# A change to a kernel

A Trainium2 kernel in Tile for eight cores. Each change is traced through the code before it is run; then its result is given, and at the end why.

## The inputs

From the reference program:

~~~python
D_MODEL = 1024
BATCH = 1
SEQ = 256
DEPTH = 2
GRID_W = 64
CTX_LEN = 256
D_CONV = D_MODEL // 4
CONV_K = 3
D_GMLP = D_MODEL // 4
GMLP_GROUPS = 4
GMLP_CHUNK = 128
HEAD_DIM = 64
N_HEADS = D_MODEL // 128
N_KV_HEADS = N_HEADS // 4
Q_PER_KV = N_HEADS // N_KV_HEADS
WINDOW = 128
ATT_BLOCK = 128
ROPE_BASE = 10000.0
N_BRANCH = 3
D_FF_DENSE = ((8 * D_MODEL // 3) + 255) // 256 * 256
N_EXPERTS = 8
TOP_K = 2
D_FF_EXPERT = 7 * D_MODEL // 2
N_DENSE = (DEPTH + 1) // 2
N_MOE = DEPTH // 2
EPS = 1e-6
NEG_INF = -1e30
OFF_CONV = 0
OFF_GMLP = OFF_CONV + 3 * D_CONV
OFF_Q = OFF_GMLP + 2 * D_GMLP
OFF_K = OFF_Q + N_HEADS * HEAD_DIM
OFF_V = OFF_K + N_KV_HEADS * HEAD_DIM
OFF_GATE = OFF_V + N_KV_HEADS * HEAD_DIM
D_IN = OFF_GATE + N_BRANCH * D_MODEL
KV_W = N_KV_HEADS * HEAD_DIM
kernel_name = "hybrid_parallel_conv_gmlp_swa_moe_dit"
_drawn_inputs = setup_float32
def setup_float32(seed: int = 0) -> dict:
    key = jax.random.key(0)
    ks = jax.random.split(key, 24)
    f32 = jnp.float32
    def nrm(k, shape, scale):
        return jax.random.normal(k, shape, f32) * scale
    D = D_MODEL
    return {
        "x": nrm(ks[0], (BATCH, SEQ, D), 1.0),
        "c": nrm(ks[1], (BATCH, D), 1.0),
        "ctx": nrm(ks[2], (BATCH, CTX_LEN, D), 1.0),
        "c_ctx": nrm(ks[3], (D,), 1.0),
        "w_mod": nrm(ks[4], (DEPTH, D, 6 * D), 0.5 * D ** -0.5),
        "b_mod": nrm(ks[5], (DEPTH, 6 * D), 0.01),
        "norm1_g": 1.0 + nrm(ks[6], (DEPTH, D), 0.05),
        "norm2_g": 1.0 + nrm(ks[7], (DEPTH, D), 0.05),
        "w_in": nrm(ks[8], (DEPTH, D, D_IN), D ** -0.5),
        "conv_w": nrm(ks[9], (DEPTH, CONV_K, D_CONV), CONV_K ** -0.5),
        "gmlp_ws": nrm(ks[10], (DEPTH, GMLP_GROUPS, GMLP_CHUNK, GMLP_CHUNK), GMLP_CHUNK ** -0.5),
        "gmlp_b": 1.0 + nrm(ks[11], (DEPTH, GMLP_GROUPS, GMLP_CHUNK), 0.05),
        "attn_sink": nrm(ks[12], (DEPTH, N_HEADS), 0.5),
        "w_br_conv": nrm(ks[13], (DEPTH, D_CONV, D), D_CONV ** -0.5),
        "w_br_gmlp": nrm(ks[14], (DEPTH, D_GMLP, D), D_GMLP ** -0.5),
        "w_br_attn": nrm(ks[15], (DEPTH, N_HEADS * HEAD_DIM, D), (N_HEADS * HEAD_DIM) ** -0.5),
        "w_out": nrm(ks[16], (DEPTH, D, D), D ** -0.5),
        "ffn_w_gu": nrm(ks[17], (N_DENSE, D, 2 * D_FF_DENSE), D ** -0.5),
        "ffn_w_d": nrm(ks[18], (N_DENSE, D_FF_DENSE, D), D_FF_DENSE ** -0.5),
        "moe_router": nrm(ks[19], (N_MOE, D, N_EXPERTS), D ** -0.5),
        "moe_w_gu": nrm(ks[20], (N_MOE, N_EXPERTS, D, 2 * D_FF_EXPERT), D ** -0.5),
        "moe_w_d": nrm(ks[21], (N_MOE, N_EXPERTS, D_FF_EXPERT, D), D_FF_EXPERT ** -0.5),
        "final_norm_g": 1.0 + nrm(ks[22], (D,), 0.05),
    }
def setup_float32(seed=0):
    import zlib
    import numpy as np
    out = dict(_drawn_inputs(seed))
    spreads = {}
    factors = {'ctx': 11.53, 'gmlp_b': 4.459, 'attn_sink': 50.546}
    for name, (base, spread) in spreads.items():
        noise = np.random.default_rng([zlib.crc32(name.encode()), seed]).standard_normal(out[name].shape)
        drawn = base * np.exp(spread * noise) if base else spread * noise
        out[name] = __import__('jax').numpy.asarray(drawn.astype(out[name].dtype))
    for name, factor in factors.items():
        out[name] = (out[name] * factor).astype(out[name].dtype)
    return out
def setup_inputs():
    return {k: jnp.asarray(v).astype(jnp.bfloat16) for k, v in setup_float32(0).items()}
~~~

## The kernel

This version passes the check below. Parts that the changes do not touch are left out, as marked.

~~~python
from contextlib import ExitStack
import numpy as np
from concourse import mybir
import concourse.bass as bass
from concourse.masks import make_identity
ALL = ("core_a", "core_b", "hbm")
BF = mybir.dt.bfloat16
F32 = mybir.dt.float32
U32 = mybir.dt.uint32
I32 = mybir.dt.int32
ALU = mybir.AluOpType
ACT = mybir.ActivationFunctionType
AX = mybir.AxisListType
G = [list(range(8))]
EPS = 1e-6
NSLOT = 14
NEG = -1e30
def input_shard_spec():
    return {
        "w_mod": (None, None, ALL),
        "b_mod": (None, ALL),
        "norm2_g": (None, ALL),
# ... lines 23 to 33 left out
def _tables():
# ... lines 35 to 46 left out
    return np.ascontiguousarray(tab.astype(np.float32))
def kernel(tc, ins, outs):
    nc = tc.nc
    with ExitStack() as es:
        _body(nc, tc, ins, outs, es)
def _body(nc, tc, ins, outs, es):
    P = es.enter_context(tc.tile_pool(name="const", bufs=1))
    PS = es.enter_context(tc.psum_pool(name="ps", bufs=1))
    def ptile(shape, dt, name):
        return P.tile(shape, dt, name=name)
    ex = ExitStack()
    E_ = ex.enter_context(tc.tile_pool(name="early", bufs=1))
    W = ex.enter_context(tc.tile_pool(name="work", bufs=2))
    def etile(shape, dt, name):
        return E_.tile(shape, dt, name=name)
    def mm():
        return PS.tile([128, 512], F32, name="mm", tag="mm", bufs=5)
    def tp():
        return PS.tile([128, 1024], BF, name="tp", tag="tp", bufs=2)
    def sm():
        return PS.tile([128, 512], F32, name="sm", tag="sm", bufs=1)
    V, S, T = nc.vector, nc.scalar, nc.tensor
# ... lines 69 to 75 left out
    wmod = [E_.tile([128, 8, 768], BF, name="wmod0", tag="big", bufs=2), None]
# ... lines 77 to 80 left out
    nc.scalar.dma_start(out=rows[28:36, :], in_=R8(ins["norm1_g"][0, :]))
    nc.sync.dma_start(out=xin[0][:], in_=xsrc[0].rearrange("(t p) d -> p t d", p=128))
    nc.sync.dma_start(out=wmod[0][:], in_=ins["w_mod"][0].rearrange("(k p) c -> p k c", p=128))
    pid = nc.sync.partition_id()
    pida = nc.scalar.partition_id()
    nc.scalar.dma_start(out=rows2[0:1, :], in_=ins["norm1_g"][1:2, bass.ds(pida * 128, 128)])
    nc.scalar.dma_start(out=rows2[1:3, :], in_=ins["norm2_g"][:, :])
    nc.scalar.dma_start(out=rows2[3:4, :], in_=ins["final_norm_g"].rearrange("(o p) -> o p", o=1))
    ident = ptile([128, 128], BF, "ident")
    make_identity(nc, ident[:])
# ... lines 91 to 101 left out
    tab = ptile([128, 2, 256], F32, "tab")
    win = ins["w_in"]
    kvh = pid // 4
    def kc(l, off, w):
        return win[l, :, bass.ds(off, w)].rearrange("(k p) c -> p k c", p=128)
    LW = [{}, {}]
    def pieces(out, l, off, w, step):
        for k in range(0, 8, step):
            nc.sync.dma_start(out=out[:, k:k + step], in_=win[l, k * 128:(k + step) * 128, bass.ds(off, w)].rearrange("(k p) c -> p k c", p=128))
    def load_first(l, step):
        d = LW[l]
        if l == 0:
            qk, rt, cu = [etile([128, 8, 128], BF, n)[:] for n in ("wqk0", "wrot0", "wcu0")]
        else:
            lb = P.tile([128, 3, 8, 128], BF, name="lb", tag="acts1")
            qk, rt, cu = lb[:, 0], lb[:, 1], lb[:, 2]
        vv = (etile if l == 0 else ptile)([128, 8, 96], BF, f"wvv{l}")
        pieces(qk[:, :, 0:64], l, pid * 64 + 1280, 64, step)
        pieces(qk[:, :, 64:128], l, kvh * 64 + 1792, 64, step)
        pieces(vv[:, :, 0:64], l, kvh * 64 + 1920, 64, step)
        pieces(vv[:, :, 64:96], l, pid * 32 + 1024, 32, step)
        if l == 0:
            nc.sync.dma_start(out=tab[:], in_=tabd[:])
        for j in range(4):
            pieces(cu[:, :, j * 32:j * 32 + 32], l, pid * 32 + 256 * j, 32, step)
        gw = ptile([128, 128], BF, f"gw{l}")
        nc.sync.dma_start(out=gw[:], in_=ins["gmlp_ws"][l, bass.ds(pid // 2, 1)].rearrange("o p q -> p (o q)"))
        gb = ptile([64, 128], BF, f"gb{l}")
        nc.sync.dma_start(out=gb[32:64, :], in_=ins["gmlp_b"][l, bass.ds(pid // 2, 1), :].to_broadcast([32, 128]))
        sk = ptile([128, 1], BF, f"sk{l}")
        nc.sync.dma_start(out=sk[:], in_=ins["attn_sink"][l:l + 1, 0:1].to_broadcast([128, 1]))
        cw = ptile([32, 3], BF, f"cw{l}")
        nc.sync.dma_start(out=cw[:], in_=ins["conv_w"][l].rearrange("k c -> c k"))
        d.update(qk=qk, rt=rt, cu=cu, vv=vv, gw=gw, gb=gb, sk=sk, cw=cw)
    def load_second(l):
        d = LW[l]
        ga = (etile([128, 8, 384], BF, f"wga{l}") if l == 0 else P.tile([128, 8, 384], BF, name="wga1", tag="acts0"))[:]
        for j in range(3):
            pieces(ga[:, :, j * 128:j * 128 + 128], l, pid * 128 + (2048 + 1024 * j), 128, 2)
        br = etile([128, 8, 128], BF, f"wbrn{l}")
        nc.sync.dma_start(out=br[:, 0:2, :], in_=ins["w_br_conv"][l].rearrange("(k p) c -> p k c", p=128))
        nc.sync.dma_start(out=br[:, 2:4, :], in_=ins["w_br_gmlp"][l].rearrange("(k p) c -> p k c", p=128))
        for k in range(0, 4, 2):
            nc.sync.dma_start(out=br[:, 4 + k:6 + k, :], in_=ins["w_br_attn"][l, k * 128:(k + 2) * 128].rearrange("(k p) c -> p k c", p=128))
        wo = (etile if l == 0 else ptile)([128, 8, 128], BF, f"wo{l}")
        for k in range(0, 8, 2):
            nc.sync.dma_start(out=wo[:, k:k + 2, :], in_=ins["w_out"][l, k * 128:(k + 2) * 128].rearrange("(k p) c -> p k c", p=128))
        d.update(ga=ga, br=br, wo=wo)
    def prep_first(l):
        d = LW[l]
        sv = d["qk"].rearrange("p k (b two i) -> p (k b) two i", two=2, i=16)
        dv = d["rt"].rearrange("p k (b two i) -> p (k b) two i", two=2, i=16)
        V.tensor_copy(dv[:, :, 0, :], sv[:, :, 1, :])
        V.tensor_copy(dv[:, :, 1, :], sv[:, :, 0, :])
        skn = ptile([128, 1], F32, f"skn{l}")
        V.tensor_scalar_mul(skn[:], d["sk"][:], -1.0)
        skp = ptile([128, 1], F32, f"skp{l}")
        V.tensor_copy(skp[:], d["sk"][:])
        cwf = ptile([32, 3], F32, f"cwf{l}")
        V.tensor_copy(cwf[:], d["cw"][:])
        pt = tp()
        T.transpose(pt[:, 0:128], d["gw"][:], ident[:])
        gwt = ptile([128, 128], BF, f"gwt{l}")
        V.tensor_copy(gwt[:], pt[:, 0:128])
        cwd = ptile([32, 3, 32], BF, f"cwd{l}")
        for j in range(3):
            V.tensor_scalar_mul(cwd[:, j, :], ident[0:32, 0:32], cwf[:, j:j + 1])
        d.update(skn=skn, skp=skp, cwd=cwd, gwt=gwt)
    def prep_second(l):
        br = LW[l]["br"]
        wb = (etile if l == 0 else ptile)([128, 8, 128], BF, f"wbr{l}")
        for half in range(2):
            pm = mm()
            for j in range(4):
                a = half * 4 + j
                o = pm[:, j * 128:(j + 1) * 128]
                if a < 4:
                    for c2 in range(2):
                        T.matmul(o[64 * c2:64 * c2 + 64, :], lhsT=i32[:, a % 2, :], rhs=br[:, (a // 2) * 2 + c2, :], start=True, stop=True)
                else:
                    for c4 in range(4):
                        T.matmul(o[32 * c4:32 * c4 + 32, :], lhsT=i64[:, a - 4, :], rhs=br[:, 4 + c4, :], start=True, stop=True, skip_group_check=True)
            S.copy(wb[:, half * 4:half * 4 + 4, :], pm[:].rearrange("p (a c) -> p a c", a=4))
        LW[l]["wb"] = wb
    load_first(0, 8)
    xo = []
    for s in range(2):
        t = etile([128, 2, 128], BF, f"xo{s}")
        nc.sync.dma_start(out=t[:], in_=xsrc[s][:, bass.ds(pid * 128, 128)].rearrange("(t p) d -> p t d", p=128))
        xo.append(t)
    load_second(0)
    bufs = {}
    phys = {n: ptile([128, 8, 256], BF, n) for n in ("bxA", "bxB", "bcA", "bcB")}
    for n, b in (("y00", "bxA"), ("mix00", "bxB"), ("xt10", "bxA"), ("red0", "bxB"), ("xt20", "bxA"), ("y10", "bxB"),
                 ("mix10", "bxA"), ("xt3", "bxB"), ("red3", "bxA"), ("xt4", "bxB"),
                 ("y01", "bcA"), ("mix01", "bcB"), ("xt11", "bcA"), ("red1", "bcB"), ("xt21", "bcA")):
        bufs[n] = phys[b]
    for n in ("m0", "m1", "gst0", "gst1"):
        bufs[n] = phys[n] = ptile([128, 8, 24 if n == "gst0" else 12], F32, n)
    for n in ("st10", "st11", "st20", "st21", "st3", "st4"):
        bufs[n] = phys[n] = ptile([128, 8, 2], F32, n)
    cc = es.enter_context(tc.collective(replica_groups=G, shared_outs=[b[:] for b in phys.values()], sems=len(bufs)))
    sems = dict(zip(bufs, cc.sems))
    def xch(name, src, **kw):
        inc = cc.remote_dma_broadcast_einops(bufs[name][:], src, remote_sem=sems[name], **kw)
        cc.wait_inc(sems[name], inc, acquire=[bufs[name][:]])
        return bufs[name]
    AG = dict(repeat="R p f -> S p R f")
    A2A = dict(rearrange="R p S f -> S p R f")
    def rsqrt(v, n, name, mid=()):
        mid = list(mid)
        hv = W.tile([128, n], F32, name=f"hv{name}", tag=f"rs_hv{n}")
        V.tensor_scalar_mul(hv[:], v, -0.5)
        t = W.tile([128, n], F32, name=f"rt{name}", tag=f"rs_t{n}")
# ... lines 216 to 218 left out
        def other():
            if mid:
                mid.pop(0)()
        for _ in range(2):
# ... lines 223 to 232 left out
    me = ptile([128, 2], F32, "me")
    nc.sync.dma_start(out=me[:], in_=eid[0:1, bass.ds((pid // 2) * 2, 2)].to_broadcast([128, 2]))
    iod = nc.inline_tensor(np.tile(np.arange(256, dtype=np.float32), (128, 1)))
    iota = ptile([128, 256], F32, "iota")
    nc.sync.dma_start(out=iota[:], in_=iod[:])
    tri = ptile([128, 128], BF, "tri")
    nc.gpsimd.memset(tri[:], 1.0)
# ... lines 240 to 248 left out
    ET = mybir.EngineType
    order = es.enter_context(ExitStack())
    order.enter_context(tc.manual_schedule(engines={ET.PE, ET.Activation, ET.DVE, ET.Pool}))
    sil = W.tile([16, 128], F32, name="sil")
# ... lines 253 to 261 left out
    M = [None, None]
    own = [None, None]
    SH = [None, None]
    def ada(l):
        pm = sm()
        for j in range(6):
            for k in range(8):
                T.matmul(pm[:, j * 2:j * 2 + 2], lhsT=wmod[l][:, k, j * 128:(j + 1) * 128], rhs=cTv[:, k, :], start=(k == 0), stop=(k == 7))
        mo = ptile([128, 6, 2], F32, f"mown{l}")
        b = cols[:, 16 + 6 * l:22 + 6 * l]
        for w in range(2):
            V.tensor_add(mo[:, :, w], pm[:, 0:12].rearrange("p (j w) -> p j w", w=2)[:, :, w], b)
        buf = xch(f"m{l}", mo[:].rearrange("p j w -> p (j w)"), **AG)
        M[l] = buf[:].rearrange("p r (j w) -> p (r j) w", w=2)
    def ada_tail(l):
        o = ptile([128, 6, 2], F32, f"own{l}")
        src = M[l].rearrange("p (a d) w -> p a d w", d=8)[:, :, bass.ds(pid, 1), :]
        nc.sync.dma_start(out=o[:].rearrange("p a (o w) -> p a o w", o=1), in_=src)
        own[l] = o
        shb = ptile([128, 2, 8, 2], BF, f"shb{l}")
        for i in range(2):
            V.tensor_copy(shb[:, i], M[l][:, i * 24:i * 24 + 8, :])
        SH[l] = shb
# ... lines 285 to 287 left out
    ssq = W.tile([128, 4], F32, name="ssq")
    junk = E_.tile([128, 2, 1024], BF, name="junk")
# ... lines 290 to 292 left out
    vv = W.tile([128, 4], F32, name="vv")
# ... lines 294 to 301 left out
    def turn(s, hk):
        pt = mm()
        ptv = pt[:].bitcast(BF).rearrange("p (k n) -> p k n", k=4)
        for k in range(4):
            for t in range(2):
                kk = hk * 4 + k
                T.transpose(ptv[:, k, t * 128:(t + 1) * 128], xin[s][:, t, kk * 128:(kk + 1) * 128], ident[:])
        return ptv
    def settle(s, hk, ptv):
        for k in range(4):
            kk = hk * 4 + k
            if hk:
                S.activation(h[s][:, kk, :], ptv[:, k, :], ACT.Identity, scale=a1[:, s, kk:kk + 1], bias=M[0][:, kk, s:s + 1])
            else:
                V.tensor_scalar(h[s][:, kk, :], ptv[:, k, :], a1[:, s, kk:kk + 1], M[0][:, kk, s:s + 1], ALU.mult, ALU.add)
# ... lines 317 to 324 left out
    def proj(ps, wt, hh, n=256, c0=0, c1=128, bias=None):
        for k in range(8):
            T.matmul(ps, lhsT=wt[:, k, c0:c1], rhs=hh[:, k, 0:n], start=(k == 0), stop=(k == 7 and bias is None))
        if bias is not None:
            T.matmul(ps, lhsT=bias[0][:, bias[2] + c0:bias[2] + c1], rhs=bias[1][:], start=False, stop=True)
    kT, vS = {}, {}
    gstat = {}
    def first(l, s, hh, full, nrm=None):
        d = LW[l]
        pq, pv = mm(), mm()
        pc = mm() if full else None
        stop = nrm is None
        for j, w in enumerate(("qk", "rt") if s == 0 else ("qk",)):
            for k in range(8):
                T.matmul(pq[:, j * 256:(j + 1) * 256], lhsT=d[w][:, k, :], rhs=hh[:, k, :], start=(k == 0 and (stop or j == 0)), stop=(stop and k == 7), skip_group_check=not stop)
        nv = 96 if full else 64
        for t in range(2):
            for k in range(8):
                T.matmul(pv[:, t * 128:t * 128 + nv], lhsT=hh[:, k, t * 128:(t + 1) * 128], rhs=d["vv"][:, k, 0:nv], start=(k == 0 and (stop or t == 0)), stop=(stop and k == 7), skip_group_check=not stop)
        if full:
            for k in range(8):
                T.matmul(pc[:, 0:256], lhsT=d["cu"][:, k, :], rhs=hh[:, k, :], start=(k == 0), stop=(stop and k == 7), skip_group_check=not stop)
        return pq, pv, pc
    def first_shift(s, ps, full, srow, brow):
        pq, pv, pc = ps
        for j in range(2 if s == 0 else 1):
            T.matmul(pq[:, j * 256:(j + 1) * 256], lhsT=brow[:, j * 128:(j + 1) * 128], rhs=srow[:], start=False, stop=True, skip_group_check=True)
        nv = 96 if full else 64
        for t in range(2):
            T.matmul(pv[:, t * 128:t * 128 + nv], lhsT=srow[:, t * 128:(t + 1) * 128], rhs=brow[:, 256:256 + nv], start=False, stop=True, skip_group_check=True)
        if full:
            T.matmul(pc[:, 0:256], lhsT=brow[:, 352:480], rhs=srow[:], start=False, stop=True, skip_group_check=True)
    kT, vS, qT, yS, uS, vgS, gstat, gA = {}, {}, {}, {}, {}, {}, {}, {}
    def take_qk(l, s, pq, rb=None):
        nm = f"{l}{s}"
        q = W.tile([64, 256], BF, name="q", tag="q")
        k_ = ptile([64, 256], BF, f"kT{nm}")
        if s == 0:
            tb = tab
            if rb is not None:
                tb = W.tile([128, 2, 256], F32, name="tabr")
                V.tensor_mul(tb[:], tab[:], rb[:].unsqueeze(1).to_broadcast([128, 2, 256]))
            t1 = W.tile([128, 2, 256], F32, name="t1")
            V.tensor_mul(t1[:], pq[:].rearrange("p (j n) -> p j n", j=2), tb[:])
            V.tensor_add(q[:], t1[0:64, 0, :], t1[0:64, 1, :])
            V.tensor_add(k_[:], t1[64:128, 0, :], t1[64:128, 1, :])
        elif rb is not None:
            V.tensor_mul(k_[:], pq[64:128, 0:256], rb[64:128, :])
        else:
            V.tensor_copy(q[:], pq[0:64, 0:256])
            S.copy(k_[:], pq[64:128, 0:256])
        qT[nm], kT[nm] = q, k_
    def take_v(l, s, pv, full, rs=None):
        nm = f"{l}{s}"
        v = ptile([128, 2, 64], BF, f"v{nm}")
        vg = W.tile([128, 2, 32], F32, name="vg", tag="vg")
        pvv = pv[:].rearrange("p (t c) -> p t c", c=128)
        if rs is None:
            if full:
                S.activation(vg[:], pvv[:, 0:2, 64:96], ACT.Gelu_apprx_tanh)
            V.tensor_copy(v[:], pvv[:, 0:2, 0:64])
        else:
            for t in range(2):
                if full:
                    S.activation(vg[:, t, :], pvv[:, t, 64:96], ACT.Gelu_apprx_tanh, scale=rs[:, t:t + 1])
            for t in range(2):
                V.tensor_scalar_mul(v[:, t, :], pvv[:, t, 0:64], rs[:, t:t + 1])
        vS[nm], vgS[nm] = v, vg
        if full:
            for t in range(2):
                V.bn_stats(gstat[l][:, s * 12 + t * 6:s * 12 + t * 6 + 6], vg[:, t, :])
    CV = {}
    def take_cu(l, s, pc, rb=None):
        nm = f"{l}{s}"
        u = W.tile([64, 256], BF, name="u", tag="u")
        hs = W.tile([32, 256], F32, name="hs")
        bg = W.tile([32, 256], F32, name="bg")
        ch = W.tile([32, 258], BF, name="ch")
        nc.gpsimd.memset(ch[:], 0.0)
        if rb is None:
            S.activation(u[32:64, :], pc[96:128, 0:256], ACT.Gelu_apprx_tanh)
            S.copy(hs[:], pc[64:96, 0:256])
            S.copy(bg[:], pc[0:32, 0:256])
            V.tensor_mul(ch[:, 1:257], pc[32:64, 0:256], hs[:])
        else:
            ut = W.tile([64, 256], F32, name="ut")
            V.tensor_mul(ut[32:64, :], pc[96:128, 0:256], rb[96:128, :])
            S.activation(u[32:64, :], ut[32:64, :], ACT.Gelu_apprx_tanh)
            V.tensor_mul(hs[:], pc[64:96, 0:256], rb[64:96, :])
            V.tensor_mul(hs[:], hs[:], rb[0:32, :])
            V.tensor_mul(ch[:, 1:257], pc[32:64, 0:256], hs[:])
            V.tensor_mul(bg[:], pc[0:32, 0:256], rb[0:32, :])
        uS[nm] = u
        CV[nm] = ch, bg
    def conv(l, s):
        nm = f"{l}{s}"
        ch, bg = CV[nm]
        y = (etile if l == 0 else ptile)([128, 256], BF, f"ys{nm}")
        yS[nm] = y
        pcv = mm()
        for j in range(3):
            T.matmul(pcv[0:32, 0:256], lhsT=LW[l]["cwd"][:, j, :], rhs=ch[:, j:j + 256], start=(j == 0), stop=(j == 2))
        V.tensor_mul(y[0:32, :], bg[:], pcv[0:32, 0:256])
    def gates_mm(l, s, hh, stop=True):
        pgs = []
        for j0, j1 in ((0, 2), (2, 3)):
            pg = mm()
            for j in range(j0, j1):
                for k in range(8):
                    T.matmul(pg[:, (j - j0) * 256:(j - j0 + 1) * 256], lhsT=LW[l]["ga"][:, k, j * 128:(j + 1) * 128], rhs=hh[:, k, :], start=(k == 0 and (stop or j == j0)), stop=(stop and k == 7), skip_group_check=not stop)
            pgs.append(pg)
        return pgs
    def gates_shift(pgs, srow, brow):
        for j in range(3):
            T.matmul(pgs[j // 2][:, (j % 2) * 256:(j % 2 + 1) * 256], lhsT=brow[:, 480 + j * 128:608 + j * 128], rhs=srow[:], start=False, stop=True, skip_group_check=True)
    def gates_act(l, s, pgs, rb=None):
        ga = (etile if l == 0 else ptile)([128, 3, 256], BF, f"ga{l}{s}")
        for (j0, j1), pg in zip(((0, 2), (2, 3)), pgs):
            n = j1 - j0
            src = pg[:, 0:n * 256].rearrange("p (j n) -> p j n", j=n)
            if rb is not None:
                gt = W.tile([128, 2, 256], F32, name="gt")
                V.tensor_mul(gt[:, 0:n, :], src, rb[:].unsqueeze(1).to_broadcast([128, n, 256]))
                src = gt[:, 0:n, :]
            S.activation(ga[:, j0:j1, :], src, ACT.Tanh, scale=0.5)
        gA[f"{l}{s}"] = ga
    GL = {}
    def gmlp_stats(l, n, mid=()):
        stv = bufs[f"gst{l}"][:].rearrange("p r (t c) -> p t r c", c=6)
        mv = W.tile([128, n, 2], F32, name="mv")
        for t in range(n):
            V.bn_aggr(mv[:, t, :], stv[:, t])
        ve = W.tile([128, n], F32, name="ve")
        V.tensor_scalar_add(ve[:], mv[:, :, 1], EPS)
        GL[l] = mv, rsqrt(ve[:], n, f"G{l}", mid)
    def gmlp_vn(l, s):
        mv, rs = GL[l]
        vn = W.tile([128, 2, 32], BF, name="vn")
        for t in range(2):
            c = s * 2 + t
            V.tensor_scalar(vn[:, t, :], vgS[f"{l}{s}"][:, t, :], mv[:, c, 0:1], rs[:, c:c + 1], ALU.subtract, ALU.mult)
        pg = sm()
        for t in range(2):
            T.matmul(pg[32:64, t * 128:(t + 1) * 128], lhsT=vn[:, t, :], rhs=LW[l]["gwt"][:], start=True, stop=True)
        return pg
    def gmlp_out(l, s, pg):
        nm = f"{l}{s}"
        sp = W.tile([64, 256], F32, name="sp")
        V.tensor_add(sp[32:64, :].rearrange("p (t n) -> p t n", t=2), pg[32:64, 0:256].rearrange("p (t n) -> p t n", t=2), LW[l]["gb"][32:64, :].unsqueeze(1).to_broadcast([32, 2, 128]))
        V.tensor_mul(yS[nm][32:64, :], sp[32:64, :], uS[nm][32:64, :])
    def scores(l, s, n):
        ps = mm()
        qs = qT[f"{l}{s}"][:, n * 128:(n + 1) * 128]
        if s == 0:
            mc = 128 if n == 0 else 0
            T.matmul(ps[:, 0:256], lhsT=qs, rhs=kT[f"{l}0"][:], start=True, stop=False, skip_group_check=True)
            T.matmul(ps[:, mc:mc + 128], lhsT=ident[:], rhs=msk[:, n, :], start=False, stop=True, skip_group_check=True)
            T.matmul(ps[:, 256:512], lhsT=qs, rhs=kT[f"{l}1"][:], start=True, stop=True, skip_group_check=True)
        else:
            T.matmul(ps[:, 0:256], lhsT=qs, rhs=kT[f"{l}1"][:], start=True, stop=True)
        return ps
    def smax_m(l, s, ps):
        w = 512 if s == 0 else 256
        mx = W.tile([128, 1], F32, name="mx", bufs=2)
        V.reduce_max(mx[:], ps[:, 0:w], axis=AX.X)
        nm_ = W.tile([128, 1], F32, name="nm", bufs=2)
        V.tensor_scalar(nm_[:], mx[:], -0.125, LW[l]["skn"][:, 0:1], ALU.mult, ALU.min)
        return ps, nm_, w
    def smax_e(l, x):
        ps, nm_, w = x
        p = W.tile([128, 512], BF, name="p", bufs=2)
        sm_ = W.tile([128, 1], F32, name="sme", bufs=2)
        es_ = W.tile([128, 1], F32, name="es", bufs=2)
        S.activation(es_[:], LW[l]["skp"][:], ACT.Exp, bias=nm_[:, 0:1])
        S.activation(p[:, 0:w], ps[:, 0:w], ACT.Exp, scale=0.125, bias=nm_[:, 0:1], accum_out=sm_[:])
        return p, sm_, es_, w
    def smax_a(l, s, ps):
        return smax_e(l, smax_m(l, s, ps))
    def smax_b(x):
        p, sm_, es_, w = x
        V.tensor_add(sm_[:], sm_[:], es_[:])
        iv = W.tile([128, 1], F32, name="iv", bufs=2)
        V.reciprocal(iv[:], sm_[:])
        pb = W.tile([128, 512], BF, name="pb", bufs=2)
        V.tensor_scalar_mul(pb[:, 0:w], p[:, 0:w], iv[:, 0:1])
        pt = tp()
        for j in range(w // 128):
            T.transpose(pt[:, j * 128:(j + 1) * 128], pb[:, j * 128:(j + 1) * 128], ident[:])
        return pt, w
    def av_a(x):
        pt, w = x
        pT = W.tile([128, 512], BF, name="pT", bufs=2)
        V.tensor_copy(pT[:, 0:w], pt[:, 0:w])
        return pT, w
    def av_b(l, s, n, x):
        pT, w = x
        nk = w // 128
        po = mm()
        vs = ([vS[f"{l}0"][:, 0, :], vS[f"{l}0"][:, 1, :]] if s == 0 else []) + [vS[f"{l}1"][:, 0, :], vS[f"{l}1"][:, 1, :]]
        for j in range(nk):
            T.matmul(po[64:128, 0:128], lhsT=vs[j], rhs=pT[:, j * 128:(j + 1) * 128], start=(j == 0), stop=(j == nk - 1))
        S.copy(yS[f"{l}{s}"][64:128, n * 128:(n + 1) * 128], po[64:128, 0:128])
    def send_y(l, s):
        return xch(f"y{l}{s}", yS[f"{l}{s}"][:], repeat="R (a b) f -> S (R b) a f", sizes={"a": 8})
    def mixed(l, s):
        nm = f"{l}{s}"
        ya, ga = bufs["y" + nm], gA[nm]
        mix = P.tile([128, 256], BF, name="mx" + nm, tag=f"mx{s}")
        t = []
        for j, (a0, a1_) in enumerate(((0, 2), (2, 4), (4, 8))):
            pb = mm()
            for a in range(a0, a1_):
                T.matmul(pb[:, 0:256], lhsT=LW[l]["wb"][:, a, :], rhs=ya[:, a, :], start=(a == a0), stop=(a == a1_ - 1))
            m_ = W.tile([128, 256], F32, name=f"mg{j}")
            V.scalar_tensor_tensor(m_[:], ga[:, j, :], 1.0, pb[:, 0:256], ALU.add, ALU.mult)
            t.append(m_)
        V.tensor_add(t[0][:], t[0][:], t[1][:])
        V.tensor_add(mix[:], t[0][:], t[2][:])
        return xch(f"mix{nm}", mix[:], **AG)
    def wout(l, s):
        ma = bufs[f"mix{l}{s}"]
        po = mm()
        for k in range(8):
            T.matmul(po[:, 0:256], lhsT=LW[l]["wo"][:, k, :], rhs=ma[:, k, :], start=(k == 0), stop=(k == 7))
        return po
    def send_norm(x, a, tag, s):
        xt = P.tile([128, 256], BF, name=f"xs{tag}{s}", tag=f"xs{s or 0}", bufs=2)
        V.tensor_scalar_mul(xt[:], x[:], a)
        xch(f"xt{tag}{s}", xt[:], **AG)
        sq = W.tile([128, 256], BF, name="sq")
        S.activation(sq[:], x[:], ACT.Square)
        ps = sm()
        for t in range(2):
            T.matmul(ps[:, t:t + 1], lhsT=sq[:, t * 128:(t + 1) * 128], rhs=ones[:], start=True, stop=True)
        so = ptile([128, 2], F32, f"so{tag}{s}")
        V.tensor_copy(so[:], ps[:, 0:2])
        xch(f"st{tag}{s}", so[:], **AG)
    def recv_rstd(tag, s, mid=()):
        st = bufs[f"st{tag}{s}"]
        v = W.tile([128, 2], F32, name="v2")
        V.tensor_reduce(v[:], st[:].rearrange("p r t -> p t r"), axis=AX.X, op=ALU.add)
        V.tensor_scalar(v[:], v[:], 1.0 / 1024, EPS, ALU.mult, ALU.add)
        return rsqrt(v[:], 2, f"N{tag}{s}", mid), v
    def norm_a(tag, s, mid=()):
        rs, v = recv_rstd(tag, s, mid)
        sv = W.tile([128, 2, 2], BF, name="sv")
        V.memset(sv[:], 0.0)
        V.tensor_mul(sv[:, :, s], v[:], rs[:])
        dgs = []
        for t in range(2):
            dg = W.tile([128, 128], F32, name="dg", bufs=2)
            V.tensor_scalar_mul(dg[:], identf[:], rs[:, t:t + 1])
            dgs.append(dg)
        return rs, sv, dgs
    def norm_b(x):
        rs, sv, dgs = x
        pr = tp()
        for t in range(2):
            T.transpose(pr[0:2, t * 128:(t + 1) * 128], sv[:, t, :], ident[:])
        srow = W.tile([2, 256], BF, name="srow", bufs=2)
        S.copy(srow[:], pr[0:2, 0:256])
        pb = sm()
        for t in range(2):
            T.matmul(pb[:, t * 128:(t + 1) * 128], lhsT=onesf[:], rhs=dgs[t][:], start=True, stop=True)
        rb = W.tile([128, 256], F32, name="rb", bufs=2)
        S.copy(rb[:], pb[:, 0:256])
        return rs, rb, srow
    def brows(l, i, parts, name):
        w = sum(c for _, c in parts)
        out = (etile if l == 0 else ptile)([2, w], BF, name)
        o = 0
        for wt, c in parts:
            for c0 in range(0, c, 384):
                n = min(384, c - c0)
                pm = mm()
                for k in range(8):
                    T.matmul(pm[0:2, 0:n], lhsT=SH[l][:, i, k, :], rhs=wt[:, k, c0:c0 + n], start=(k == 0), stop=(k == 7))
                S.copy(out[:, o:o + n], pm[0:2, 0:n])
                o += n
        return out
    def gain(l, par, s, grow, name):
        a = ptile([128, 1], F32, name)
        V.scalar_tensor_tensor(a[:], own[l][:, par, s:s + 1], 1.0, cols[:, grow:grow + 1], ALU.add, ALU.mult)
        return a
    def halfgate(l, par, s, name, f=0.5):
        a = ptile([128, 1], F32, name)
        V.tensor_scalar_mul(a[:], own[l][:, par, s:s + 1], f)
        return a
    wgu = E_.tile([128, 8, 704], BF, name="wgu", tag="big", bufs=2)
    gsrc = ins["ffn_w_gu"][0]
    for j in range(2):
        for k in range(0, 8, 2):
            nc.sync.dma_start(out=wgu[:, k:k + 2, j * 352:(j + 1) * 352], in_=gsrc[k * 128:(k + 2) * 128, bass.ds(pid * 352 + 2816 * j, 352)].rearrange("(k p) c -> p k c", p=128))
    wfd = etile([128, 3, 1024], BF, "wfd")
    dsrc = ins["ffn_w_d"][0]
    for k in range(3):
        n = 128 if k < 2 else 96
        for j in range(2):
            nc.sync.dma_start(out=wfd[0:n, k, j * 512:(j + 1) * 512], in_=dsrc[k * 128:k * 128 + n, j * 512:(j + 1) * 512])
    wmod[1] = E_.tile([128, 8, 768], BF, name="wmod1", tag="big", bufs=2)
    for k in range(8):
        nc.sync.dma_start(out=wmod[1][:, k, :], in_=ins["w_mod"][1, k * 128:(k + 1) * 128, :])
    load_first(1, 8)
    load_second(1)
    rtr = ptile([128, 8, 8], BF, "rtr")
    nc.sync.dma_start(out=rtr[:], in_=ins["moe_router"][0].rearrange("(k p) e -> p k e", p=128))
    x1, x2 = [None, None], [None, None]
    gstat[0] = ptile([128, 24], F32, "gs0")
    f1 = first(0, 1, h[1], True)
    take_qk(0, 1, f1[0])
    take_v(0, 1, f1[1], True)
    f0 = first(0, 0, h[0], True)
    take_v(0, 0, f0[1], True)
    xch("gst0", gstat[0][:], **AG)
    take_cu(0, 1, f1[2])
    take_cu(0, 0, f0[2])
    take_qk(0, 0, f0[0])
    sc = [scores(0, 1, n) for n in range(2)]
    pg1 = gates_mm(0, 1, h[1])
    sa = [smax_a(0, 1, p) for p in sc]
    conv(0, 1)
    conv(0, 0)
    sc0 = [scores(0, 0, n) for n in range(2)]
    sb = [smax_b(x) for x in sa]
    at = [av_a(x) for x in sb]
    gates_act(0, 1, pg1)
    for n in range(2):
        av_b(0, 1, n, at[n])
    pg0 = gates_mm(0, 0, h[0])
    sm0 = []
    gmlp_stats(0, 4, [lambda n=n: sm0.append(smax_m(0, 0, sc0[n])) for n in range(2)])
    sa = [smax_e(0, x) for x in sm0]
    pg = gmlp_vn(0, 1)
    gmlp_out(0, 1, pg)
    send_y(0, 1)
    sb = [smax_b(x) for x in sa]
    pg = gmlp_vn(0, 0)
    at = [av_a(x) for x in sb]
    gates_act(0, 0, pg0)
    for n in range(2):
        av_b(0, 0, n, at[n])
    gmlp_out(0, 0, pg)
    send_y(0, 0)
    prep_second(0)
    bf0 = brows(0, 1, [(wgu[:, :, 0:352], 352), (wgu[:, :, 352:704], 352)], "bf0")
    mixed(0, 1)
    mixed(0, 0)
    pt = tp()
    T.transpose(pt[:, 0:128], rows2[:], ident[:])
    V.tensor_copy(cols[:, 36:40], pt[:, 0:4])
    for s in (1, 0):
        pt = tp()
        for t in range(2):
            T.transpose(pt[:, t * 128:(t + 1) * 128], xo[s][:, t, :], ident[:])
        S.copy(x0T[s][:], pt[:, 0:256])
    FC = ((0, 128), (128, 256), (256, 352))
    def ffn_mm(s, i, stop=False):
        xt = bufs[f"xt1{s}"]
        f0, f1 = FC[i]
        pg = mm()
        for j in range(2):
            for k in range(8):
                T.matmul(pg[0:f1 - f0, j * 256:(j + 1) * 256], lhsT=wgu[:, k, 352 * j + f0:352 * j + f1], rhs=xt[:, k, :], start=(k == 0 and j == 0), stop=False, skip_group_check=True)
        return pg
    def ffn_act(s, i, pg, nrm, act):
        f0, f1 = FC[i]
        n = f1 - f0
        for j in range(2):
            T.matmul(pg[0:n, j * 256:(j + 1) * 256], lhsT=bf0[:, 352 * j + f0:352 * j + f1], rhs=nrm[2][:], start=False, stop=True, skip_group_check=True)
        gu = W.tile([128, 2, 256], F32, name="gu")
        V.tensor_mul(gu[0:n], pg[0:n, :].rearrange("p (j n) -> p j n", j=2), nrm[1][0:n, :].unsqueeze(1).to_broadcast([n, 2, 256]))
        sg = W.tile([128, 256], F32, name="sg")
        S.activation(sg[0:n, :], gu[0:n, 0, :], ACT.Silu)
        V.tensor_mul(act[0:n, i, :], sg[0:n, :], gu[0:n, 1, :])
    def ffn_down(s, act):
        part = E_.tile([128, 8, 256], BF, name="part", bufs=2)
        for dd in range(4):
            pd = mm()
            for j in range(2):
                d = dd * 2 + j
                for i, (f0, f1) in enumerate(FC):
                    n = f1 - f0
                    T.matmul(pd[:, j * 256:(j + 1) * 256], lhsT=wfd[0:n, i, d * 128:(d + 1) * 128], rhs=act[0:n, i, :], start=(i == 0), stop=(i == 2))
            if dd % 2:
                V.tensor_copy(part[:, dd * 2:dd * 2 + 2, :], pd[:].rearrange("p (j n) -> p j n", j=2))
            else:
                S.copy(part[:, dd * 2:dd * 2 + 2, :], pd[:].rearrange("p (j n) -> p j n", j=2))
        xch(f"red{s}", part[:], **A2A)
    def res2(s):
        rd = bufs[f"red{s}"]
        pr = mm()
        for k in range(8):
            T.matmul(pr[:, 0:256], lhsT=ident[:], rhs=rd[:, k, :], start=(k == 0), stop=(k == 7))
        x2[s] = ptile([128, 256], F32, f"x2{s}")
        V.scalar_tensor_tensor(x2[s][:], pr[:, 0:256], own[0][:, 5, s:s + 1], x1[s][:], ALU.mult, ALU.add)
        send_norm(x2[s], g2[s][:, 0:1], 2, s)
    def res1(s):
        po = wout(0, s)
        x1[s] = ptile([128, 256], F32, f"x1{s}")
        V.scalar_tensor_tensor(x1[s][:], po[:, 0:256], hg[s][:, 0:1], x0T[s][:], ALU.mult, ALU.add)
        send_norm(x1[s], g1[s][:, 0:1], 1, s)
# ... lines 726 to 728 left out
    p0 = ffn_mm(1, 0)
    na = norm_a(1, 1)
    p1 = ffn_mm(1, 1)
    n1 = norm_b(na)
    act1, act0 = W.tile([128, 3, 256], BF, name="act"), W.tile([128, 3, 256], BF, name="act")
    ffn_act(1, 0, p0, n1, act1)
    res1(0)
    ffn_act(1, 1, p1, n1, act1)
    p2 = ffn_mm(1, 2)
    ffn_act(1, 2, p2, n1, act1)
    ada(1)
    p0 = ffn_mm(0, 0)
    na = norm_a(1, 0)
    ffn_down(1, act1)
    n0 = norm_b(na)
    ffn_act(0, 0, p0, n0, act0)
    p1 = ffn_mm(0, 1)
    ffn_act(0, 1, p1, n0, act0)
    p2 = ffn_mm(0, 2)
    ffn_act(0, 2, p2, n0, act0)
    ada_tail(1)
    g2 = [gain(1, 1, s, 36, f"ga11{s}") for s in range(2)]
    res2(1)
    ffn_down(0, act0)
    prep_first(1)
    d1 = LW[1]
    b1 = brows(1, 0, [(d1["qk"], 128), (d1["rt"], 128), (d1["vv"][:], 96), (d1["cu"], 128), (d1["ga"], 384)], "b1")
    lgb = ptile([128, 8], F32, "lgb")
    res2(0)
    shx = E_.tile([128, 8, 128], BF, name="shx", bufs=1)
    V.tensor_copy(shx[:], SH[1][:, 1, :, 0:1].to_broadcast([128, 8, 128]))
    prep_second(1)
    plb = sm()
    for k in range(8):
        T.matmul(plb[:, 0:8], lhsT=shx[:, k, :], rhs=rtr[:, k, :], start=(k == 0), stop=(k == 7))
    V.tensor_copy(lgb[:], plb[:, 0:8])
    ex.close()
    WB = es.enter_context(tc.tile_pool(name="wexpB", bufs=1, reuse_waits="tile"))
    wl = ExitStack()
    W = wl.enter_context(tc.tile_pool(name="workL", bufs=1, reuse_waits="tile"))
    half = pid % 2
    def load_gu(i, u, few):
        w_ = WB.tile([128, 8, 2, 256], BF, name="we", tag="we", bufs=NSLOT)
        src = ins["moe_w_gu"][0, i]
        st = 8 if few else 2
        for j in range(2):
            for k in range(0, 8, st):
                nc.sync.dma_start(out=w_[:, k:k + st, j, :], in_=src[k * 128:(k + st) * 128, bass.ds(half * 1792 + (j * 3584 + u * 256), 256)].rearrange("(k p) c -> p k c", p=128))
        return w_
    def load_d(i, u, few):
        w_ = WB.tile([128, 4, 1024], BF, name="we", tag="we", bufs=NSLOT)
        src = ins["moe_w_d"][0, i]
        n = min(4, 14 - u * 4)
        if few:
            nc.sync.dma_start(out=w_[:, 0:n, :], in_=src[u * 512:u * 512 + n * 128, :].rearrange("(k p) c -> p k c", p=128))
        else:
            for k in range(n):
                for j in range(2):
                    nc.sync.dma_start(out=w_[:, k, j * 512:(j + 1) * 512], in_=src[u * 512 + k * 128:u * 512 + (k + 1) * 128, j * 512:(j + 1) * 512])
        return w_
    plan = []
    for i in range(2):
        plan += [(load_gu, i, u) for u in range(7)] + [(load_d, i, u) for u in range(4)]
    wexp = {}
    def load_units(lo, hi, few):
        for f, i, u in plan[lo:hi]:
            wexp[f is load_d, i, u] = f(i, u, few)
    load_units(0, NSLOT, False)
    gstat[1] = ptile([128, 12], F32, "gs1")
    hg1 = halfgate(1, 2, 0, "hg1")
    g3 = gain(1, 4, 0, 38, "ga21")
    na = norm_a(2, 1)
    f1 = first(1, 1, bufs["xt21"], False, True)
    nc1 = norm_b(na)
    first_shift(1, f1, False, nc1[2], b1)
    take_qk(1, 1, f1[0], nc1[1])
    take_v(1, 1, f1[1], False, nc1[0])
    hx = bufs["xt20"]
    na = norm_a(2, 0)
    f0 = first(1, 0, hx, True, True)
    nx1 = norm_b(na)
    first_shift(0, f0, True, nx1[2], b1)
    take_v(1, 0, f0[1], True, nx1[0])
    xch("gst1", gstat[1][:], **AG)
    take_qk(1, 0, f0[0], nx1[1])
    pg0 = gates_mm(1, 0, hx, False)
    sc0 = [scores(1, 0, n) for n in range(2)]
    gates_shift(pg0, nx1[2], b1)
    take_cu(1, 0, f0[2], nx1[1])
    conv(1, 0)
    sa = [smax_a(1, 0, p) for p in sc0]
    gmlp_stats(1, 2)
    sb = [smax_b(x) for x in sa]
    pg = gmlp_vn(1, 0)
    gmlp_out(1, 0, pg)
    at = [av_a(x) for x in sb]
    for n in range(2):
        av_b(1, 0, n, at[n])
    send_y(1, 0)
    gates_act(1, 0, pg0, nx1[1])
    mixed(1, 0)
    po = wout(1, 0)
    x3 = ptile([128, 256], F32, "x3")
    V.scalar_tensor_tensor(x3[:], po[:, 0:256], hg1[:, 0:1], x2[0][:], ALU.mult, ALU.add)
    def send3(x, a, tag):
        send_norm(x, a, tag, "")
    send3(x3, g3[:, 0:1], 3)
    order.close()
    wl.close()
    W = es.enter_context(tc.tile_pool(name="workM", bufs=1, reuse_waits="tile"))
    def ltile(shape, dt, name, tag=None):
        return W.tile(shape, dt, name=name, tag=tag or name)
    xt3 = bufs["xt3"]
    lg = W.tile([128, 2, 8], F32, name="lg")
    pl = sm()
    for t in range(2):
        for k in range(8):
            T.matmul(pl[:, t * 8:(t + 1) * 8], lhsT=xt3[:, k, t * 128:(t + 1) * 128], rhs=rtr[:, k, :], start=(k == 0), stop=(k == 7))
    htok = ltile([128, 2, 1024], BF, "htok", "hB")
    pts = []
    for t in range(2):
        pt = tp()
        for k in range(8):
            T.transpose(pt[:, k * 128:(k + 1) * 128], xt3[:, k, t * 128:(t + 1) * 128], ident[:])
        pts.append(pt)
    rs3 = recv_rstd(3, "")[0]
    for t in range(2):
        V.scalar_tensor_tensor(lg[:, t, :], pl[:, t * 8:(t + 1) * 8], rs3[:, t:t + 1], lgb[:], ALU.mult, ALU.add)
        S.activation(htok[:, t, :], pts[t][:], ACT.Copy, scale=rs3[:, t:t + 1])
    top = W.tile([128, 2, 8], F32, name="top")
    ix = W.tile([128, 2, 8], U32, name="ix")
    for t in range(2):
        V.max(out=top[:, t, :], in_=lg[:, t, :])
        V.max_index(out=ix[:, t, :], in_max=top[:, t, :], in_values=lg[:, t, :])
    eq = W.tile([128, 2, 2, 2], F32, name="eq")
    for i in range(2):
        V.tensor_scalar(eq[:, :, :, i].rearrange("p c t -> p t c"), ix[:, :, 0:2], me[:, i:i + 1], None, ALU.is_equal)
    mask = W.tile([128, 2, 2], F32, name="mask")
    V.tensor_add(mask[:], eq[:, 0], eq[:, 1])
    maskb = W.tile([128, 2, 2], BF, name="maskb")
    V.tensor_copy(maskb[:], mask[:])
    pp = sm()
    T.matmul(pp[:, 0:2], lhsT=tri[:], rhs=maskb[:, 0, :], start=True, stop=True, skip_group_check=True)
    T.matmul(pp[:, 2:4], lhsT=tri[:], rhs=maskb[:, 1, :], start=True, stop=False, skip_group_check=True)
    T.matmul(pp[:, 2:4], lhsT=onesb[:], rhs=maskb[:, 0, :], start=False, stop=True, skip_group_check=True)
    T.matmul(pp[:, 4:6], lhsT=onesb[:], rhs=maskb[:, 0, :], start=True, stop=False, skip_group_check=True)
    T.matmul(pp[:, 4:6], lhsT=onesb[:], rhs=maskb[:, 1, :], start=False, stop=True, skip_group_check=True)
    cnt = W.tile([1, 4], I32, name="cnt")
    V.tensor_scalar_max(cnt[:, 0:2], pp[0:1, 4:6], 1.0)
    c2 = W.tile([1, 2], F32, name="c2")
    V.tensor_scalar(c2[:], pp[0:1, 4:6], 128.5, 255.0, ALU.is_ge, ALU.mult)
    V.tensor_scalar_add(cnt[:, 2:4], c2[:], 1.0)
    pos = W.tile([128, 2, 2], F32, name="pos")
    V.tensor_copy(pos[:], pp[:, 0:4].rearrange("p (t i) -> p t i", t=2))
    _, nv_ = nc.values_load_multi_w_load_instructions(cnt[0:1, :], engines=(mybir.EngineType.PE,), min_val=1, max_val=256)
    sr = [T.shape_register(4 + i) for i in range(4)]
    mv_ins = T.move_shape(sr, [[(1, n)] for n in nv_])
    dep = mybir.DependencyClass.NoSync
    def dmm(out, lhsT, rhs, r, **kw):
        x = T.matmul(out.shape_from_register(sr[r]), lhsT=lhsT, rhs=rhs.shape_from_register(sr[r]), **kw)
        tc.add_manual_dep(x.ins, mv_ins.ins.name, dep, mybir.DependencyReason.DATA) if False else None
        return x
    se = []
    for i in range(2):
        e_ = ltile([128, 2, 256], BF, f"se{i}")
        for t in range(2):
            V.tensor_scalar(e_[:, t, :], iota[:], pos[:, t, i:i + 1], mask[:, t, i:i + 1], ALU.is_equal, ALU.mult)
        se.append(e_)
    df = W.tile([128, 2], F32, name="df")
    V.tensor_sub(df[:], top[:, :, 0], top[:, :, 1])
    th = W.tile([128, 2], F32, name="th")
    S.activation(th[:], df[:], ACT.Tanh, scale=0.5)
    gate = W.tile([128, 2, 2], F32, name="gate")
    V.tensor_sub(gate[:], eq[:, 0], eq[:, 1])
    for t in range(2):
        V.scalar_tensor_tensor(gate[:, t, :], gate[:, t, :], th[:, t:t + 1], mask[:, t, :], ALU.mult, ALU.add)
    V.tensor_scalar_mul(gate[:], gate[:], 0.5)
    banks = [mm() for _ in range(5)]
    for b in banks:
        V.memset(b[:], 0.0)
    nb = [0]
    def bank():
        nb[0] += 1
        return banks[nb[0] % 5]
    def ev(o, i, n):
        if n % 2:
            S.copy(o, i)
        else:
            V.tensor_copy(o, i)
    hg = []
    for i in range(2):
        h_ = ltile([128, 8, 256], BF, f"hg{i}", f"hg{i}")
        for kk in range(4):
            ph = bank()
            for k in range(2):
                for t in range(2):
                    d = (kk * 2 + k) * 128
                    dmm(ph[:, k * 256:(k + 1) * 256], htok[:, t, d:d + 128], se[i][:, t, :], i, start=(t == 0), stop=(t == 1))
            if kk % 2:
                for k in range(2):
                    S.activation(h_[:, kk * 2 + k, :], ph[:, k * 256:(k + 1) * 256], ACT.Identity, bias=M[1][:, 24 + kk * 2 + k, 0:1])
            else:
                V.tensor_add(h_[:, kk * 2:kk * 2 + 2, :], ph[:].rearrange("p (k n) -> p k n", k=2), M[1][:, 24 + kk * 2:26 + kk * 2, 0:1].to_broadcast([128, 2, 256]))
        hg.append(h_)
    gT = []
    for i in range(2):
        g_ = W.tile([128, 2, 256], BF, name="selg")
# ... lines 936 to 942 left out
        V.tensor_copy(x[:], pt[:, 0:512].rearrange("p (s n) -> p s n", s=2))
        gT.append(x)
    load_units(NSLOT, len(plan), True)
    ye = []
    for i in range(2):
        a_ = P.tile([128, 14, 256], BF, name=f"ac{i}", tag=f"acts{i}")
        for f in range(14):
            w_ = wexp[False, i, f // 2]
            pg = bank()
            c = (f % 2) * 128
            for j in range(2):
                for k in range(8):
                    dmm(pg[:, j * 256:(j + 1) * 256], w_[:, k, j, c:c + 128], hg[i][:, k, :], i, start=(k == 0), stop=(k == 7))
            sg = WB.tile([128, 256], F32, name="sgm", bufs=2)
            S.activation(sg[:], pg[:, 0:256], ACT.Silu)
            V.tensor_mul(a_[:, f, :], sg[:], pg[:, 256:512])
        yT = ltile([128, 8, 256], BF, f"yT{i}", ("hA", "hB")[i])
        for dd in range(4):
# ... lines 961 to 967 left out
        for st in range(2):
# ... lines 969 to 971 left out
            ev(y_[:, st, :], pt[:], st)
        ye.append(y_)
    part = ltile([128, 8, 256], BF, "partm")
    for dd in range(4):
        pd = bank()
        for j in range(2):
            d = (dd * 2 + j) * 128
            o_ = pd[:, j * 256:(j + 1) * 256]
            for i in range(2):
                T.matmul(o_, lhsT=ye[i][:, 0, d:d + 128], rhs=gT[i][:, 0, :], start=(i == 0), stop=False, skip_group_check=True)
            for i in range(2):
                dmm(o_, ye[i][:, 1, d:d + 128], gT[i][:, 1, :], 2 + i, start=False, stop=(i == 1), skip_group_check=True)
        ev(part[:, dd * 2:dd * 2 + 2, :], pd[:].rearrange("p (j n) -> p j n", j=2), dd)
    rd = xch("red3", part[:], **A2A)
# ... lines 986 to 993 left out
    for t in range(2):
# ... lines 995 to 997 left out
        V.tensor_scalar_mul(o[:, t, :], pt[:], rs[:, t:t + 1])
        nc.sync.dma_start(out=outs[0][0, t * 128:(t + 1) * 128, :], in_=o[:, t, :])
~~~

## The check

Each version is built for the chip and then run in the instruction-level simulator with its race detector on. The run must end, and the outputs must be finite and agree with the reference within bounds. A version can fail by a data race, a semaphore race, a deadlock, NaN or inf, wrong values, a read of memory that it has not written, or a refusal by the build. The simulator fills memory that was never written with NaN and refuses most reads of bytes that still belong to an earlier tile. Tile gives a tile its slot at its first write; tiles of one tag take their slots in the order in which the code first writes them, while other ready work may be reordered; a deadlock over slots is found when the kernel is built. The race detector takes semaphore waits and drains, with what follows from them, as order. Queue order serves between TensorE's matmuls and transposes, except in the row-tile case below; on another engine it does not order a compute instruction's write after an earlier compute instruction's read, whatever the distance. It also counts as data races, when nothing orders them, two engines on one PSUM bank and 32-partition quadrant, reads included; two matmuls from different row tiles of one tiling mode into one bank and quadrant; and two Pool instructions in which different Q7 cores both read or both write the same 16 partitions, the cores being counted from each operand's start partition. A wait on an engine's compute instruction covers its earlier compute instructions. Most reads of SBUF or PSUM bytes last written under another tensor's name are refused, padding included.

## Change 1, to the kernel above

~~~diff
--- before.py
+++ after.py
@@ -613,8 +613,8 @@
     wgu = E_.tile([128, 8, 704], BF, name="wgu", tag="big", bufs=2)
     gsrc = ins["ffn_w_gu"][0]
     for j in range(2):
-        for k in range(0, 8, 2):
-            nc.sync.dma_start(out=wgu[:, k:k + 2, j * 352:(j + 1) * 352], in_=gsrc[k * 128:(k + 2) * 128, bass.ds(pid * 352 + 2816 * j, 352)].rearrange("(k p) c -> p k c", p=128))
+        for k in range(8):
+            nc.sync.dma_start(out=wgu[:, k, j * 352:(j + 1) * 352], in_=gsrc[k * 128:(k + 1) * 128, bass.ds(pid * 352 + 2816 * j, 352)])
     wfd = etile([128, 3, 1024], BF, "wfd")
     dsrc = ins["ffn_w_d"][0]
     for k in range(3):
@@ -623,8 +623,9 @@
             nc.sync.dma_start(out=wfd[0:n, k, j * 512:(j + 1) * 512], in_=dsrc[k * 128:k * 128 + n, j * 512:(j + 1) * 512])
     wmod[1] = E_.tile([128, 8, 768], BF, name="wmod1", tag="big", bufs=2)
     for k in range(8):
-        nc.sync.dma_start(out=wmod[1][:, k, :], in_=ins["w_mod"][1, k * 128:(k + 1) * 128, :])
-    load_first(1, 8)
+        for j in range(2):
+            nc.sync.dma_start(out=wmod[1][:, k, j * 384:(j + 1) * 384], in_=ins["w_mod"][1, k * 128:(k + 1) * 128, j * 384:(j + 1) * 384])
+    load_first(1, 4)
     load_second(1)
     rtr = ptile([128, 8, 8], BF, "rtr")
     nc.sync.dma_start(out=rtr[:], in_=ins["moe_router"][0].rearrange("(k p) e -> p k e", p=128))
@@ -645,6 +646,7 @@
     conv(0, 1)
     conv(0, 0)
     sc0 = [scores(0, 0, n) for n in range(2)]
+    prep_second(0)
     sb = [smax_b(x) for x in sa]
     at = [av_a(x) for x in sb]
     gates_act(0, 1, pg1)
@@ -665,10 +667,10 @@
         av_b(0, 0, n, at[n])
     gmlp_out(0, 0, pg)
     send_y(0, 0)
-    prep_second(0)
-    bf0 = brows(0, 1, [(wgu[:, :, 0:352], 352), (wgu[:, :, 352:704], 352)], "bf0")
     mixed(0, 1)
+    bf0 = [brows(0, 1, [(wgu[:, :, j * 352:(j + 1) * 352], 352)], f"bf0{j}") for j in range(1)]
     mixed(0, 0)
+    bf0.append(brows(0, 1, [(wgu[:, :, 352:704], 352)], "bf01"))
     pt = tp()
     T.transpose(pt[:, 0:128], rows2[:], ident[:])
     V.tensor_copy(cols[:, 36:40], pt[:, 0:4])
@@ -690,7 +692,7 @@
         f0, f1 = FC[i]
         n = f1 - f0
         for j in range(2):
-            T.matmul(pg[0:n, j * 256:(j + 1) * 256], lhsT=bf0[:, 352 * j + f0:352 * j + f1], rhs=nrm[2][:], start=False, stop=True, skip_group_check=True)
+            T.matmul(pg[0:n, j * 256:(j + 1) * 256], lhsT=bf0[j][:, f0:f1], rhs=nrm[2][:], start=False, stop=True, skip_group_check=True)
         gu = W.tile([128, 2, 256], F32, name="gu")
         V.tensor_mul(gu[0:n], pg[0:n, :].rearrange("p (j n) -> p j n", j=2), nrm[1][0:n, :].unsqueeze(1).to_broadcast([n, 2, 256]))
         sg = W.tile([128, 256], F32, name="sg")
@@ -751,8 +753,14 @@
     res2(1)
     ffn_down(0, act0)
     prep_first(1)
+    na = norm_a(2, 1)
+    f1 = first(1, 1, bufs["xt21"], False, True)
     d1 = LW[1]
     b1 = brows(1, 0, [(d1["qk"], 128), (d1["rt"], 128), (d1["vv"][:], 96), (d1["cu"], 128), (d1["ga"], 384)], "b1")
+    nc1 = norm_b(na)
+    first_shift(1, f1, False, nc1[2], b1)
+    take_qk(1, 1, f1[0], nc1[1])
+    take_v(1, 1, f1[1], False, nc1[0])
     lgb = ptile([128, 8], F32, "lgb")
     res2(0)
     shx = E_.tile([128, 8, 128], BF, name="shx", bufs=1)
@@ -797,12 +805,6 @@
     gstat[1] = ptile([128, 12], F32, "gs1")
     hg1 = halfgate(1, 2, 0, "hg1")
     g3 = gain(1, 4, 0, 38, "ga21")
-    na = norm_a(2, 1)
-    f1 = first(1, 1, bufs["xt21"], False, True)
-    nc1 = norm_b(na)
-    first_shift(1, f1, False, nc1[2], b1)
-    take_qk(1, 1, f1[0], nc1[1])
-    take_v(1, 1, f1[1], False, nc1[0])
     hx = bufs["xt20"]
     na = norm_a(2, 0)
     f0 = first(1, 0, hx, True, True)
@@ -814,12 +816,13 @@
     pg0 = gates_mm(1, 0, hx, False)
     sc0 = [scores(1, 0, n) for n in range(2)]
     gates_shift(pg0, nx1[2], b1)
+    sm0 = []
+    gmlp_stats(1, 2, [lambda n=n: sm0.append(smax_m(1, 0, sc0[n])) for n in range(2)])
+    sa = [smax_e(1, x) for x in sm0]
+    pg = gmlp_vn(1, 0)
     take_cu(1, 0, f0[2], nx1[1])
     conv(1, 0)
-    sa = [smax_a(1, 0, p) for p in sc0]
-    gmlp_stats(1, 2)
     sb = [smax_b(x) for x in sa]
-    pg = gmlp_vn(1, 0)
     gmlp_out(1, 0, pg)
     at = [av_a(x) for x in sb]
     for n in range(2):
@@ -904,8 +907,6 @@
         V.scalar_tensor_tensor(gate[:, t, :], gate[:, t, :], th[:, t:t + 1], mask[:, t, :], ALU.mult, ALU.add)
     V.tensor_scalar_mul(gate[:], gate[:], 0.5)
     banks = [mm() for _ in range(5)]
-    for b in banks:
-        V.memset(b[:], 0.0)
     nb = [0]
     def bank():
         nb[0] += 1
~~~

### Trace

1. The hunks, in order.
- `wgu` load: four two-row DMAs per half become eight one-row DMAs; tag "big".
- `wmod[1]`: each row splits into two 384-column DMAs; `load_first(1, 4)` halves the piece length.
- `prep_second(0)` moves up, behind `sc0`; tag "mm", tile `wbr0`.
- `bf0` becomes two tiles, `bf00` and `bf01`, placed around `mixed(0, 0)`; `ffn_act` indexes `bf0[j][:, f0:f1]`.
- `norm_a(2, 1)` to `take_v(1, 1, ...)` move ahead of `ex.close()`; tags mm, tp, sm and the first "work" pool.
- In layer 1, `gmlp_stats`, `smax_m`, `smax_e` and `gmlp_vn` move ahead of `take_cu`.
- The memsets of the five `banks` go away.

2. DMA splits. `wgu[:, k, j * 352:(j + 1) * 352]` for k = 0, 4, 7 is [128, 352] and the source is 128 rows by 352; the eight trips cover every k and both halves. `wmod[1]` takes columns 0:384 and 384:768, all 768. With step 4, `pieces` does k = 0 and 4, writing 0:4 and 4:8 from 512 rows each. Coverage is complete.

3. Does `prep_second(0)` find its inputs and a slot? `br` is loaded by `load_second(0)`, and i32/i64 are built in left-out lines ahead of `order`. Live mm tiles there: `pg1` (two, read later by `gates_act`) and `sc0` (two, read by `smax_m` later). The `sc` pair was read by `smax_a`, and each conv tile by its `V.tensor_mul`. That is 4 of 5. Half 0 takes the fifth; `S.copy(wb[:, half * 4:...` releases it, and half 1 takes it again. That copy stands ahead of `gates_act` on ScalarE and depends only on TensorE work that needs this free slot. With slots given from the free ones, no cycle forms.

4. `bf0`. Each `brows` call has one part of 352 columns, so one trip with n = 352 and a [2, 352] tile. For j = 1, i = 2 the operand is `bf0[1][:, 256:352]`, 96 columns, matching `pg[0:96]`. Old column 352 + 256 held the same weight column. `bf01` is appended before the first `ffn_act`, and the two mm tiles are freed by their copies. Values agree.

5. The moved `norm_a(2, 1)` block. Is `xt21` sent before its read? `res2(1)` runs `send_norm(..., 2, 1)`, issuing `xt21` and `st21`, and it stands earlier in the code on every core, so no core waits for a send behind its own wait. LW[1] comes from `load_first(1, 4)`, and "rt" from `prep_first(1)`; only "qk" and "vv" are read for s = 1. `first` holds pq and pv, 2 of 5 slots; `brows` cycles one mm at a time through its copies, leaving room. `first_shift` reads `b1` after it is built, and `norm_b` takes one tp and the one sm tile, whose earlier user `so` copy is done in order.

6. Do work-pool tiles outlive `ex.close()`? `nc1[1]` is read in `take_qk` (`V.tensor_mul(k_[:], pq[64:128, 0:256], rb[64:128, :])`) and `nc1[0]` in `take_v`, both before the close. What survives, `kT11` and `v11`, are `ptile`. The `q` and `vg` tiles of this call are never written or read. The lifetime question closes.

7. Layer 1 reorder. At `gmlp_stats` the live mm tiles are pg0 (two), sc0 (two) and pc: five. No mm is taken until `conv`; by then `smax_e` has read sc0 and `take_cu` pc. `gst1` was sent before. `gmlp_vn` holds the single sm tile until `gmlp_out`; between them stand `take_cu`, `conv` (mm) and `smax_b` (tp), none using sm. `gmlp_out` reads `uS` and writes into `yS`, made by `take_cu` and `conv`, both ahead of it. The mid callbacks are popped in `rsqrt`, partly left out; layer 0 passes the same two callbacks.

8. The removed memsets. `banks = [mm() for _ in range(5)]` now has no write; each bank's first write is a `dmm`. That matmul writes `out.shape_from_register(sr[r])`, with sr[i] set from `cnt`: for r = 0, 1 it is `max(count, 1)` columns. Trip i = 0, kk = 0: `bank()` returns `banks[1]`; k = 0 writes columns 0:n, and k = 1 writes 256:256 + n. Then `V.tensor_add(h_[:, 0:2, :], ph[:].rearrange(...)` reads all 512 columns.

9. Can n be 256 everywhere? Each of 256 tokens picks two distinct experts, 512 picks over eight experts. At most two can reach 256, and then the other six have none and n = 1. So some core always has n < 256, and since experts come in pairs, at least three pairs read beyond n. An even load would be 64: columns 64:256 and 320:512 of the bank are unwritten by this tile.

10. What do those columns hold? The bank was used by earlier "mm" tiles: `scores`, `mixed`, `wout` and the like wrote them under other tensors. A start=True matmul does not help: as the Trainium skill's PSUM page says, it clears only written bits over the zero region and leaves unwritten bytes with their old data. In the earlier version the memset `for b in banks: V.memset(b[:], 0.0)` made the whole bank this tile's data. Nothing replaces it; no other full-width static write reaches `banks` before the hg loop.

11. The middle trip kk = 1 (ScalarE) reads `ph[:, k * 256:(k + 1) * 256]` in full, the same fault; later, `S.activation(sg[:], pg[:, 0:256], ACT.Silu)` repeats it for f = 0 and f = 13. The first meeting is the hg loop. Stale bytes are mostly finite and would meet columns that selection drops, but the check refuses the read itself before any value question arises.

12. Weighing: the splits, `bf0`, the moved norm block and the reorder close on the lines above. The missing initialisation of the PSUM banks is certain on every schedule for at least some cores and is met in the hg loop. The forecast is a refused read of bytes still belonging to an earlier tile.

Verdict before the run: it reads memory that it has not written, or goes out of bounds (chance of passing: 4 in 100).

### Result

The version read memory that it had not written, or went out of bounds.

~~~text
concourse.bass_interp.WorkerFailure: Worker process crashed during simulation: 1 (exit code 1), 2 (exit code 1), 3 (exit code 1), 4 (exit code 1), 5 (exit code 1), 6 (exit code 1), 7 (exit code 1), 8 (exit code 1)
Worker 1 raised RuntimeError: Attempt to read data for psum tensor mm_2137 (id: 113) accessed memory that's potentially conflicting with
- mm_1948 (line 63, id: 102)
(The other workers' errors are in this exception's `raised`, and on stderr.)
~~~

## Trying a fix

Steps 8 to 10 found this fault. The refused psum tensor `mm_2137` is likely one of the five `banks`, and `mm_1948` (line 63, the tile call in `mm()`) an earlier tile of tag "mm" whose bytes the full-width read after a `dmm` still meets. The other workers' messages are cut.

~~~diff
--- before.py
+++ after.py
@@ -908,4 +908,6 @@
     V.tensor_scalar_mul(gate[:], gate[:], 0.5)
     banks = [mm() for _ in range(5)]
+    for b in banks:
+        V.memset(b[:], 0.0)
     nb = [0]
     def bank():
~~~

Each memset writes all 512 columns of its bank before any `dmm`, so the columns past the routed count belong to this tile and hold zeros, as in the version that passed. Five writes take the five "mm" slots after earlier tiles are released, so no slot is added. The remaining risk is a second fault, hidden so far, in the reordered layer 1 or in the norm block moved ahead of `ex.close()`; the trace's count of live tiles speaks against it. Chance of passing: 86 in 100.

The patched version passed the check.

The pass confirms that the missing whole-bank writes were the refused read's cause; the patched version was not run on a chip. The patch cures the fault and gives up only the change's last hunk. The forecast's "hold zeros" is true only until a bank is reused: from i = 1, kk = 1 on, columns past the count may hold finite values of an earlier `dmm` into it. That the moved blocks are safe rests on this one combined run.

## Why change 1 failed

The deciding rule comes from the check's text: most reads of SBUF or PSUM bytes last written under another tensor's name are refused. Before the change, `for b in banks: V.memset(b[:], 0.0)` gave every column of each bank to its own tile, so that `dmm` writes narrower than the later reads did no harm.

On a chip the leftover columns enter `hg`, later full-width reads take leftovers of their own banks, and those that reach `ye` meet zero rows of `gT`. If those bytes are finite the result likely survives; a NaN or inf would not be cancelled by a zero. Not run.

The trace in hindsight. The forecast before the first run was right. Step 8 decided it, with step 10 supplying why `start=True` does not help.

Step 4 holds: `bf01` is appended before the first `ffn_act`, and 352 + 256 with 96 columns recounts correctly. Step 9 recounts: 512 picks, at most two experts at 256, so at least three of the four pairs hold an expert below 256 and read beyond n. That is a lower bound of six cores; all eight workers failed, which fits it.

Step 3's "Half 0 takes the fifth" holds: the printed lines read `sc` and the conv tiles before it, so its count of 4 of 5 stands.

The patched version keeps the moved blocks and passes, which bears out steps 3 to 7 together. Step 7 rested in part on lines of `rsqrt` that are left out.

To carry over. When a full-width initialisation of PSUM tiles is removed, compare the widths of the register-shaped matmul writes with the width of every later read of the same tile.
